# A change to a kernel

A Trainium2 kernel in Tile. Each change is traced through the code before it is run; then its result is given, and at the end why.

## The inputs

From the reference program:

~~~python
D_MODEL = 1024
BATCH = 1
SEQ = 1024
DEPTH = 1
DEC_BATCH = 8
DEC_SEQ = 8
PAST_LEN = 4096
PAGE_SIZE = 128
HEAD_DIM = 64
ATTN_W = D_MODEL // 2
CONV_W = D_MODEL // 4
POOL_W = D_MODEL - ATTN_W - CONV_W
MIX_W = ATTN_W + CONV_W + POOL_W
N_Q_HEADS = ATTN_W // HEAD_DIM
N_KV_HEADS = 2
Q_PER_KV = N_Q_HEADS // N_KV_HEADS
KV_W = N_KV_HEADS * HEAD_DIM
N_BRANCH = 3
CONV_HEADS = CONV_W // HEAD_DIM
CONV_K = 3
CONV_BUF = CONV_K - 1
POOL_WINDOWS = (2, 4, 8, 16)
POOL_GROUPS = len(POOL_WINDOWS)
POOL_GW = POOL_W // POOL_GROUPS
POOL_BUF = max(POOL_WINDOWS) - 1
CMP_BLOCK = 32
CMP_STRIDE = 16
SLC_BLOCK = 64
N_SLC = 16
WINDOW = 512
SLC_QBLOCK = 64
WIN_QBLOCK = 128
FFN_HIDDEN = -(-(8 * D_MODEL) // (3 * 256)) * 256
IN_WIDTHS = (ATTN_W,) + (KV_W,) * 6 + (N_Q_HEADS * N_BRANCH,) + (CONV_W,) * 3 + (POOL_W,)
IN_W = sum(IN_WIDTHS)
IN_SPLITS = tuple(np.cumsum(IN_WIDTHS)[:-1].tolist())
EPS = 1e-6
NEG = -1e30
FORCE = 1e4
ATTN_SCALE = HEAD_DIM ** -0.5
~~~

The reference program's inputs, by name, type and shape:

~~~text
x_prompt: float32 [1, 1024, 1024]
x_sample: float32 [8, 8, 1024]
cache_nsa_kv: float32 [1, 320, 128, 4, 2, 64]
state_win_kv: float32 [1, 8, 512, 2, 2, 64]
state_conv: float32 [1, 8, 2, 256]
state_pool: float32 [1, 8, 15, 256]
page_table: int32 [8, 32]
c_prompt: float32 [1, 1024]
c_sample: float32 [8, 1024]
norm_mix: float32 [1, 1024]
norm_ffn: float32 [1, 1024]
w_ada: float32 [1, 1024, 6144]
b_ada: float32 [1, 6144]
w_in: float32 [1, 1024, 2328]
w_out: float32 [1, 1024, 1024]
q_norm: float32 [1, 64]
k_norm: float32 [1, 3, 64]
cmp_pe: float32 [1, 2, 32, 64]
cmp_w1: float32 [1, 2, 2048, 64]
cmp_w2: float32 [1, 2, 64, 64]
conv_w: float32 [1, 3, 256]
conv_bias: float32 [1, 256]
pool_w: float32 [1, 4, 64, 64]
pool_scale: float32 [1, 256]
w_up: float32 [1, 1024, 5632]
w_down: float32 [1, 2816, 1024]
~~~

## The kernel

This version passes the check below. Parts that the changes do not touch are left out, as marked.

~~~python
from contextlib import ExitStack
import concourse.bass as bass
import concourse.tile as tile
from concourse import mybir
from concourse._compat import with_exitstack
F32 = mybir.dt.float32
F32R = mybir.dt.float32r
BF16 = mybir.dt.bfloat16
I32 = mybir.dt.int32
AF = mybir.ActivationFunctionType
OP = mybir.AluOpType
AX = mybir.AxisListType
PSUM = bass.MemoryType.PSUM
DRAM = bass.MemoryType.DRAM
P = 128
D = 1024
KT = D // P
SEQ = 1024
NB = 8
NT = 8
NS = NB * NT
T = SEQ + NS
CHUNKS = [(0, 384), (384, 384), (768, 320)]
HALF = 272
QUARTERS = [(HALF * c, HALF) for c in range(4)]
PRODUCTS = (4, 5, 2, 1, 3, 7, 6)
DOWN = ((1, 2), (3, 4), (5, 6), (7, 8), (9,), (0, 10))
# ... lines 28 to 34 left out
NPOOL = 320
# ... lines 36 to 40 left out
EARLY = 3
PACE = 0.5
EPS = 1e-6
ORDER = ["q0", "q1", "q2", "q3", "ks", "kw", "kc", "vc", "cg0", "ch0", "bg0", "cg1", "ch1", "bg1", "p0", "p1"]
# ... lines 45 to 55 left out
class Kernel:
# ... lines 57 to 62 left out
    def use(self, eng, cost, ready=0.0, table=None):
        if table is not None and table != self.table:
            self.table = table
            cost += 1.3
        self.t[eng] = max(self.t[eng], ready) + cost
        return self.t[eng]
    def spawn(self, prio, gen):
        self.tasks.append([prio if callable(prio) else lambda: prio, 0.0, gen])
# ... lines 71 to 83 left out
    def hold(self, test):
        n = 0
        while not test():
            n += 1
            assert n < 100000
            yield self.t["pe"] + 0.25
# ... lines 90 to 95 left out
    def give(self, tag, t):
        self.free[tag].append(t)
    def bank_of(self, tag):
        while not self.free[tag] or min(self.free[tag]) > self.t["pe"]:
            yield self.ready(tag)
        return self.take(tag)
# ... lines 102 to 123 left out
    def mm3(self, out, a, b, start, stop, chain=False):
        self.mm(out, a[0], b[0], start, False, chain)
        self.mm(out, a[0], b[1], False, False, chain)
        return self.mm(out, a[1], b[0], False, stop, chain)
# ... lines 128 to 134 left out
    def combine(self, out, a, b, op, n, ready=0.0, eng=None):
        cost = {"dve": 0.06 + n * 0.00107, "pool": 0.06 + n * 0.0023}
        if eng is None:
            eng = min(cost, key=lambda e: max(self.t[e], ready) + cost[e])
        (self.nc.vector if eng == "dve" else self.nc.gpsimd).tensor_tensor(out, a, b, op=op)
        return self.use(eng, cost[eng], ready) + 0.1
    def split(self, hi, lo, src, n, ready=0.0, eng="dve"):
# ... lines 142 to 153 left out
    def pool(self, name, side="right", **kw):
        return self.tc.tile_pool(name=name, bufs=1, side=side, reuse_waits="tile", **kw)
    def constants(self):
# ... lines 157 to 159 left out
        self.dram = self.ctx.enter_context(self.tc.tile_pool(name="dram", bufs=1, space=DRAM))
        def load(name, shape, dt=F32):
            t = c.tile(shape, dt, name="c_" + name)
            nc.gpsimd.dma_start(t, i[name])
            return t
        self.pt = c.tile([1, NB * PAGES], I32, name="pt")
        nc.sync.dma_start(self.pt, i["ptab"])
        self.load = load
# ... lines 168 to 183 left out
    def constants2(self):
        nc, c, load = self.nc, self.c, self.load
# ... lines 186 to 194 left out
        self.mod = c.tile([P, 6, KT, 9], F32, name="mod")
# ... lines 196 to 232 left out
    def constants3(self, c):
        nc = self.nc
        with self.pool("ctmp") as tp:
# ... lines 236 to 274 left out
            hi = tp.tile([P, 8], F32, name="hi")
# ... lines 276 to 288 left out
    def ada_rounds(self, pool, rs, bufs, eng, tag, margin=0.0):
        nc = self.nc
        steps = [(r, kq) for r in rs for kq in range(4)]
        W = {}
        def load(i):
            if i < len(steps):
                r, kq = steps[i]
                W[i] = []
                for g in range(4):
                    t = pool.tile([P, 2, 256], F32, name="wada", bufs=bufs)
                    self.ada_load = eng.dma_start(t, self.i["wada"][r * 4 + g, :, kq * 2:kq * 2 + 2, :])
                    W[i].append(t)
                W[i].append(self.use("dma", 2.9, self.t["pe"]) + 2.5)
            self.ada_loaded = i + 1
# ... lines 303 to 337 left out
    def square_sum(self, pool, ss, x, k, n, ready, width=384, eng="dve"):
        nc = self.nc
        sq = ss if k == 0 else pool.tile([P, width], F32, name="n_t", bufs=3)
        nc.scalar.activation(sq[:, :n], x, AF.Square)
        r = self.use("act", 0.09 + n * 0.00084, ready, table="silu")
        if k:
            r = self.combine(ss[:, :n], ss[:, :n], sq[:, :n], OP.add, n, r, eng)
        return r + 0.1
    def norm_load(self, c, x):
        c0, n = CHUNKS[c]
        self.x_load = self.nc.sync.dma_start(x, self.i["xT"][:, :, c0:c0 + n])
        return x, self.use("dma", n * 4096 / 380e3, self.t["pe"]) + 2.0
    def norm_scale(self, pool, c, rs, x, r, tag="b"):
# ... lines 351 to 354 left out
        if c == 2:
            ss = pool.tile([P, 384], F32, name="n_ss")
# ... lines 357 to 422 left out
        acc = yield from self.bank_of("b")
# ... lines 424 to 491 left out
        src = uv.rearrange("p v (n g c) -> p v g n c", g=2, c=8)
# ... lines 493 to 503 left out
    def compress_prompt(self, pool):
        nc = self.nc
        yield from self.hold(lambda: self.cmp_done == EARLY)
        raw = self.stream_tile()
        dst = raw.rearrange("p n (v k g c) -> p v g n k c", v=2, k=KT, g=2)
        src = self.kcv[:, :, 0:SEQ].rearrange("p v (n c k q) -> p v q n k c", n=8, c=8, k=KT)
# ... lines 510 to 578 left out
    def weights(self, pool, srcs, bufs=2, raw_bufs=2, lo_eng="dve"):
        nc = self.nc
        st = {"l": 0, "s": 0, "g": 0, "raw": {}, "hl": {}}
        def load():
            i = st["l"]
            if i < len(srcs):
                t = pool.tile([P, D], F32, name="w_raw", bufs=raw_bufs)
                nc.sync.dma_start(t, srcs[i])
                st["raw"][i] = (t, self.use("dma", 1.45, self.t["pe"]) + 2.0)
                st["l"] += 1
        def split():
            i = st["s"]
            if i < len(srcs):
# ... lines 592 to 594 left out
                hi = pool.tile([P, D], F32R, name="w_hi", bufs=bufs)
                lo = pool.tile([P, D], F32R, name="w_lo", bufs=bufs)
# ... lines 597 to 608 left out
        acc = self.bank()
# ... lines 610 to 613 left out
    def token_loads(self):
        for half in range(2):
            raw = self.stream_tile().rearrange("p a b -> p (a b)")[:, 0:1120].rearrange("p (k m) -> p k m", k=4)
            self.nc.sync.dma_start(raw, self.i["wtok"][:, half * 4:half * 4 + 4])
            self.wt_raw.append((raw, self.use("dma", 1.5, self.t["pe"]) + 2.0))
    def token_part(self, pool, h):
        nc = self.nc
        hi = pool.tile([P, KT, 280], F32R, name="wt_hi")
        lo = pool.tile([P, KT, 280], F32R, name="wt_lo")
        yield from self.hold(lambda: self.wt_raw)
        for half, (raw, at) in enumerate(self.wt_raw):
# ... lines 625 to 647 left out
    def head_norm(self, pool, out, acc, n, gain, tag="b", done=None):
# ... lines 649 to 665 left out
    def conv_steps(self, pool, j):
# ... lines 667 to 696 left out
        def bg(ch, acc):
# ... lines 698 to 700 left out
            nc.gpsimd.dma_start(self.mix_d[:, 4 + j, c0:c0 + n], ys[ch][:, :n])
        return cg, ch_, bg
    def pooling_steps(self, pool, j):
# ... lines 704 to 710 left out
        E = L + NB * 23
# ... lines 712 to 715 left out
        def step(ch, acc):
            c0, n = CHUNKS[ch]
            np_ = min(n, SEQ - c0)
            nc.scalar.activation(e[:, 15 + c0:15 + c0 + np_], acc[:, :np_], AF.Copy)
            if np_ < n:
                nc.scalar.activation(es[:, :, 15:], acc[:, np_:n].rearrange("p (b t) -> p b t", t=NT), AF.Copy)
            r = self.use("act", 0.3 + n * 0.00083, self.t["pe"])
            if ch == 2:
                self.spawn(0, finish(r))
        def finish(r):
# ... lines 726 to 742 left out
            for g, sg in enumerate((s, s2)):
# ... lines 744 to 747 left out
                nc.vector.tensor_tensor(f[r_], f[r_], e[r_, 15:31], op=OP.subtract)
                nc.vector.scalar_tensor_tensor(e[r_, 15:], sg[r_, 15:], iw, e[r_, 15:], op0=OP.mult, op1=OP.subtract)
                nc.vector.tensor_copy(e[r_, 15:31], f[r_])
            yield self.use("dve", 4.0) + 0.3
            for c0, n in CHUNKS:
# ... lines 753 to 757 left out
                y = pool.tile([P, 384], F32, name="py")
                nc.scalar.activation(y[:, :n], m[:, :n], AF.Copy, scale=self.poolsc[:, j:j + 1])
                self.use("act", 0.22 + n * 0.001, self.t["pe"])
                nc.scalar.dma_start(self.mix_d[:, 6 + j, c0:c0 + n], y[:, :n])
            self.pooled += 1
        return step
    def input_projection(self, h):
        nc = self.nc
        yield from self.hold(lambda: self.ada_loaded >= 8)
        zp_ = self.pool("zout", "left")
        zp = zp_.__enter__()
        self.vt = zp.tile([P, 9, 256], F32, name="vt_")
        self.gates = zp.tile([P, 9, 24], F32, name="gates")
        self.vcp = zp.tile([64, P], F32, name="vcp")
# ... lines 772 to 778 stand in the diff
        self.ada_pool = self.ada2.__enter__()
        with self.pool("z", "left") as z, self.pool("hn") as hn:
            load, split, get = self.weights(z, [self.i["win"][ORDER.index(n)] for n in order], raw_bufs=2, bufs=2)
            def tiles(names, step):
                for nm in names:
                    w = get()
                    load()
# ... lines 786 to 794 left out
            def qk(nm, ch, acc, c0, n):
# ... lines 796 to 801 left out
                self.spawn(0, self.head_norm(hn, out, acc, n, gain, done=done))
            load()
            load()
            split()
            self.spawn(0.5, self.late_ada())
            with self.pool("pre") as pp:
                self.spawn(0.6, self.up_weights_ahead(pp, 0))
                yield from tiles(["kc", "vc"], kcv)
                yield from self.hold(lambda: self.formed == 1)
            nc.gpsimd.dma_start(self.o["kcvcT"], self.kcv)
            z0 = self.z_steps
            self.spawn(lambda: 0.9 if self.octets <= PACE * (self.z_steps - z0) else 1.5, self.compress_more())
# ... lines 814 to 818 left out
            with self.pool("pooling") as pl:
                self.pooled = 0
                for j, names in ((0, ["ks"]), (1, ["kw"])):
# ... lines 822 to 824 left out
                    yield from self.hold(lambda: self.pooled > j)
            with self.pool("pre") as pp:
                self.spawn(0.6, self.up_weights_ahead(pp, 1))
                yield from tiles(["q0", "q1", "q2", "q3"], qk)
                yield from self.hold(lambda: self.formed == 2)
            yield from self.hold(lambda: self.prompt_at and self.heads == 18 and 5 in self.ada_at)
        self.ada2.__exit__(None, None, None)
    def up_weights_ahead(self, pool, j):
        nc = self.nc
        raw = pool.tile([P, 2, D], F32, name="p_raw")
        for x in range(2):
            nc.sync.dma_start(raw[:, x], self.i["wup"][j, x])
        at = self.use("dma", 2.9, self.t["pe"]) + 2.0
        src = self.up_operands(raw[:, 0], raw[:, 1])
        last = None
        for y, x in enumerate(PRODUCTS):
# ... lines 841 to 843 left out
            if len(src[x]) == 3:
                v = t[:, 1].bitcast(F32)
                at = self.combine(v, *src[x], 512, at, "pool")
# ... lines 847 to 863 left out
    def prompt_attention(self, pool):
        units = [(j, half, br) for j in range(8) for half in range(2) for br in ("slc", "win")]
        self.acc = None
        yield self.stacks_at
        for u, (j, half, br) in enumerate(units):
            if half == 0 and br == "slc":
                if j:
                    self.query_parts(self.query_pool, j)
            yield from self.hold(lambda: self.v_done >= u - 1)
# ... lines 873 to 878 stand in the diff
        nc, qs = self.nc, self.qs
        nc_ = 8 * j + 7
        ns = (j + 1) * P
        w0 = max(0, j - 4) * P
        nw = ns - w0
        zc = self.m_cmp[:, 56 - 8 * j:56 - 8 * j + nc_]
        if br == "slc":
            kj, off = 0, (0 if j < 7 else 64)
            seg = [(1, 64 - off, ns)] + ([(0, 0, nc_)] if j < 7 else [])
            lo, hi, mask, m0 = off, 64 + ns, self.m_slc, SEQ - ns - 64
        else:
            kj, off = 1, 64 + w0
            seg = [(2, 0, nw)] + ([(0, nw, nc_)] if j == 7 else [])
            lo, hi = 64 + w0, 64 + ns
            mask, m0 = (self.m_edge, -64 - w0) if j >= 4 else (self.m_slc, SEQ - ns - 64)
        cut = [lo, hi] if hi - lo <= 512 else [lo, lo + (hi - lo + 127) // 128 * 64, hi]
# ... lines 895 to 905 left out
        Pt = pool.tile([P, 4, SEQ], F32, name="P", bufs=2)
        ready = 0.0
        K = self.K[kj]
        for hl in range(2):
# ... lines 910 to 912 left out
            for x, (pieces, parts) in enumerate(banks):
                S = []
                for g in range(2):
                    S.append((yield from self.bank_of("S")))
                def score(g, a, p0, n, z):
                    s = slice(64 * g, 64 * g + 64)
                    return self.mm(S[g][:, p0:p0 + n], qs[z == 2][s, r], K[z == 1][s, a:a + n], z == 0, z == 2)
                self.together([lambda v=(g, *piece, z): score(*v) for piece in pieces for z in range(3) for g in (1, 0)])
                for g in range(2):
                    t[g] = self.t["pe"] + 0.1
                    for (y, col, p0, n, mk) in parts:
                        z = x if y == 0 else 0
                        nc.vector.tensor_tensor_reduce(out=Pt[:, 2 * g + hl, col:col + n], in0=S[g][:, p0:p0 + n], in1=mk,
# ... lines 926 to 928 left out
                    self.give("S", t[g])
# ... lines 930 to 949 left out
        self.spawn(0, self.values(pool, u, j, half, br, Pt, seg, ready + 0.1))
    def values(self, pool, u, j, half, br, Pt, seg, ready):
# ... lines 952 to 963 left out
        yield from self.hold(lambda: self.v_done == u)
        if br == "slc":
            self.acc = yield from self.bank_of("a")
# ... lines 967 to 1010 left out
        self.v_done = u + 1
# ... lines 1012 to 1025 left out
    def sample_select(self, pool, p, st):
# ... lines 1027 to 1038 left out
        S = yield from self.bank_of("S")
# ... lines 1040 to 1134 left out
    def sample_attention(self, pool):
# ... lines 1136 to 1143 left out
        for u in range(36):
            p, x = divmod(u, 9)
            st = sts[p]
            if x == 0 and p < 3:
                if p > 0:
                    yield from self.hold(lambda: self.combined >= p)
                self.spawn(1, self.sample_select(pool, p + 1, sts[p + 1]))
            yield from self.hold(lambda: "at" in st and u in self.loads and self.u_done >= u - 1)
            kv, at, src = self.loads.pop(u)
            yield max(at, st["at"])
            S = yield from self.bank_of("S")
            for b2 in range(2):
                self.mm(S[self.rows(b2), 0:512], self.qb[:, 2 * p + b2], kv[:, b2, :, 0:P], True, True)
# ... lines 1157 to 1159 left out
            if x < 8:
                i1 = st["bias"][:, 8 * x:8 * x + 8][:, :, None].to_broadcast([P, 8, 64])
                nc.vector.tensor_tensor_reduce(out=v(e), in0=v(S[:, 0:512]), in1=i1, scale=-1.0, scalar=3e38,
                                               op0=OP.add, op1=OP.min, accum_out=st["nm"][:, nx:nx + 1])
            else:
                nc.vector.tensor_tensor_reduce(out=e, in0=S[:, 0:512], in1=self.m_win, scale=-1.0, scalar=3e38,
                                               op0=OP.add, op1=OP.min, accum_out=st["nm"][:, nx:nx + 1])
            t = self.use("dve", 0.63, self.t["pe"] + 0.1)
            self.give("S", t)
# ... lines 1169 to 1171 left out
            self.spawn(2, self.sample_values(pool, u, st, kv, e, nx, t + 0.2, src))
            yield 0.0
    def sample_values(self, pool, u, st, kv, e, nx, ready, src):
        yield ready
        tr = yield from self.bank_of("S")
# ... lines 1177 to 1180 left out
        self.give("S", r)
        yield r
        o = yield from self.bank_of("a")
# ... lines 1184 to 1187 left out
        self.give("a", self.evac(st["part"][:, nx], o[:, 0:P], P))
# ... lines 1189 to 1191 left out
        if u % 9 == 8:
            yield from self.hold(lambda: self.u_done >= u + 1)
            yield from self.sample_combine(pool, st, u // 9)
    def sample_combine(self, pool, st, p):
# ... lines 1196 to 1198 left out
        ds_ = pool.tile([P, 4], F32, name="cs", bufs=2)
# ... lines 1200 to 1217 left out
        tr = yield from self.bank_of("S")
# ... lines 1219 to 1225 left out
        self.give("S", self.use("dve", 0.4, self.t["pe"]))
        nc.sync.dma_start(self.mix_d[:, 0:4, SEQ + 16 * p:SEQ + 16 * p + 16],
                            mo.rearrange("p r b t -> p r (b t)"))
        self.combined = p + 1
    def attention(self, ap, kp_, opened):
        self.masks(ap)
        self.use("dve", 1.0)
        yield from self.key_stacks()
        self.query_parts(ap, 0)
        with self.tc.issue_after(self.last_scale.ins):
            self.constants3(ap)
# ... lines 1237 to 1242 stand in the diff
        share = lambda: 1.9 + 0.4 * (self.cmp_done - EARLY) / (NB - EARLY)
        self.spawn(share, self.compress(cp, batches, 0))
# ... lines 1245 to 1250 stand in the diff
        nc.vector.scalar_tensor_tensor(out[:, :np_], acc[:, :np_], gate[:, m, 0:1], x[:, :np_], op0=OP.mult, op1=OP.add)
        if np_ < n:
            r = lambda a: a[:, np_:n].rearrange("p (b t) -> p b t", t=NT)
            tmp = pool.tile([P, NB, NT], F32, name="r_t", bufs=2)
            nc.vector.tensor_tensor(tmp, r(acc), gate[:, m, 1:9][:, :, None].to_broadcast([P, NB, NT]), op=OP.mult)
            nc.vector.tensor_tensor(r(out), r(x), tmp, op=OP.add)
        return self.use("dve", 0.13 + np_ * 0.00104 + (0.27 if np_ < n else 0), self.t["pe"] + 0.1)
    def halves(self, a):
        return a.rearrange("p (k m) -> p k m", m=P)
    def piece(self, pool, src, ready, eng="dve", names=("w_hi", "w_lo"), bufs=9):
        hi = pool.tile([P, 512], F32R, name=names[0], bufs=bufs)
        lo = pool.tile([P, 512], F32R, name=names[1], bufs=bufs)
        v = (lambda a: a) if len(src.shape) == 2 else self.halves
        r = self.split(v(hi), v(lo), src, 512, ready, eng)
        return hi, lo, r
    def weight_load(self, pool, src):
        t = pool.tile([P, D], F32, name="w_raw", bufs=3)
        self.nc.sync.dma_start(t, src)
# ... lines 1269 to 1276 stand in the diff
            if todo:
                raw.append(self.weight_load(wp, self.i["wout"][todo.pop(0)]))
        def split():
# ... lines 1280 to 1291 stand in the diff
                c, k0, t, at = mx.pop(0)
                for k in range(2):
                    hi = pool.tile([P, HALF], F32R, name="mh", bufs=17)
                    lo = pool.tile([P, HALF], F32R, name="ml", bufs=17)
                    r = self.split(hi, lo, t[:, k], HALF, at)
                    parts[c, k0 + k] = (hi, lo, r)
                fetch()
        fetch()
        load()
        for _ in range(3):
            fetch()
        load()
# ... lines 1304 to 1316 stand in the diff
                w = ws.pop(0)
                load()
                for c in cs:
                    yield max(w[0][2], parts[c, 0][2])
                    acc = self.bank()
                    for k in range(KT):
                        wk = [self.halves(a)[:, k % 4] for a in w[k // 4][:2]]
                        self.mm3(acc[:, :HALF], wk, parts[c, k][:2], k == 0, k == KT - 1)
                    if c == cs[-1]:
                        split()
                    xv = x1["at"](c, m)
                    r = self.residual(xv, acc[:, :HALF], m, c * HALF, HALF, self.mod[:, 2], xv, nt)
                    nc.sync.dma_start(self.x1_d[:, m, c * HALF:c * HALF + HALF], xv)
# ... lines 1330 to 1337 stand in the diff
        nc = self.nc
        c0, n = QUARTERS[ch]
        np_ = min(n, SEQ - c0)
        yield ready
        yield from self.hold(lambda: ch < 2 or self.products >= 3 * (ch - 2) + 1)
        m = yield from self.bank_of("b")
        self.mm(m[:, :n], self.mean_d, ss, True, True)
        rs = nt.tile([P, HALF], F32, name="n_rs")
        nc.scalar.activation(rs, m[:, :n], AF.Sqrt, bias=self.eps[:, 0:1])
        r = self.use("act", 0.4, self.t["pe"], table="sqrt")
        self.give("b", r)
        nc.vector.reciprocal(rs, rs)
        yield self.use("dve", n * 0.0066 + 0.1, r) - 0.5
        s, sh = self.s2, self.mod[:, 3]
        for x in range(KT):
            k = x // 2 + x % 2 * 4
            t = x1["at"](ch, k)
            nc.vector.tensor_tensor(t, t, rs, op=OP.mult)
            r = self.use("dve", n * 0.00107 + 0.06)
            if np_ < n:
                v = t[:, np_:n].rearrange("p (b t) -> p b t", t=NT)
                nc.vector.tensor_tensor(v, v, s[:, k, 1:9][:, :, None].to_broadcast([P, NB, NT]), op=OP.mult)
                nc.vector.tensor_tensor(v, v, sh[:, k, 1:9][:, :, None].to_broadcast([P, NB, NT]), op=OP.add)
                r = self.use("dve", 0.3)
            nc.scalar.activation(t[:, :np_], t[:, :np_], AF.Identity, scale=s[:, k, 0:1], bias=sh[:, k, 0:1])
            self.h2_at[ch, k] = self.use("act", 0.22 + n * 0.001, r)
            if x % 2:
                yield self.t["dve"] - 1.0
        self.n2_done += 1
    def operands(self, pool, nt, p, i, x1, H):
        if p:
            hi, lo = [pool.tile([P, 7, HALF], F32R, name=f"b_{x}{i}") for x in ("hi", "lo")]
            hi, lo = [[a[:, y] for y in range(7)] for a in (hi, lo)]
        else:
            if i == 0:
                self.first = [[pool.tile([P, 4, HALF], F32R, name=f"b_{x}{y}") for x in ("hi", "lo")] for y in range(7)]
            hi, lo = [[self.first[y][x][:, i] for y in range(7)] for x in range(2)]
        at = [self.h2_at[2 * p + c, i + 4 * h] for h in range(2) for c in range(2)]
        yield max(at) - 1.0
        B = {(h, c): x1["at"](2 * p + c, i + 4 * h) for h in range(2) for c in range(2)}
        B11, B12, B21, B22 = B[0, 0], B[0, 1], B[1, 0], B[1, 1]
        src = {4: (B21, B11, OP.subtract), 5: (B22,), 2: (B11,), 1: (B11, B22, OP.add), 3: (B12, B22, OP.subtract),
               7: (B21, B22, OP.add), 6: (B11, B12, OP.add)}
        H[p, i] = (hi, lo)
        for y, x in enumerate(PRODUCTS):
            t, r = src[x][0], max(at)
            if len(src[x]) == 3:
                t = nt.tile([P, HALF], F32, name="b_t", bufs=3)
                r = self.combine(t, *src[x], HALF, r)
            self.op_at[p] = self.split(hi[y], lo[y], t, HALF, r)
# ... lines 1388 to 1390 left out
    def up_operands(self, ra, rb):
        A11, A12 = ra[:, 0:512], ra[:, 512:1024]
        A21, A22 = rb[:, 0:512], rb[:, 512:1024]
        return {4: (A22,), 5: (A11, A12, OP.add), 2: (A21, A22, OP.add), 1: (A11, A22, OP.add), 3: (A11,),
                7: (A12, A22, OP.subtract), 6: (A21, A11, OP.subtract)}
    def unit_weights(self, wp, n, raw, out):
        nc = self.nc
        while n not in raw:
            yield 0.0
        if isinstance(raw[n], int):
            for y in range(7):
                parts = [wp.tile([P, 512], F32R, name=nm, bufs=9) for nm in ("w_hi", "w_lo")]
                for x in range(2):
                    nc.sync.dma_start(parts[x].bitcast(F32), self.w_d[raw[n], :, y, x])
                out.append((*parts, self.use("dma", 1.45, self.t["pe"]) + 2.0))
                yield
            return
        (ra, ta), (rb, tb) = raw[n]
        src = self.up_operands(ra, rb)
        for x in PRODUCTS:
            t, r = src[x][0], max(ta, tb)
            if len(src[x]) == 3:
                t = wp.tile([P, 512], F32, name="w_s", bufs=2)
                r = self.combine(t, *src[x], 512, r)
            out.append(self.piece(wp, t, r))
# ... lines 1416 to 1468 left out
    def down_operands(self, pool, j, p, g, r):
# ... lines 1470 to 1474 left out
        T = {}
        def form(x, a, b):
            u, v = {5: ("A", 0), 6: ("A", 1), 7: ("C", 0), 4: ("C", 1)}[x]
            if v == 0:
                T[u] = pool.tile([P, 2, HALF], F32, name="f_T", bufs=2)
# ... lines 1480 to 1504 left out
    def ffn(self, wp, fp, H, state, ahead):
# ... lines 1506 to 1512 left out
        raw = {}
        def load(n):
            if n < len(runs):
                j = runs[n][0]
                raw[n] = j if j < AHEAD_W else tuple(self.weight_load(wp, self.i["wup"][j, x]) for x in range(2))
        load(0)
        W = []
# ... lines 1520 to 1524 left out
        for n, (j, ps) in enumerate(runs):
# ... lines 1526 to 1549 left out
            W = nxt
            if n == NH // 2:
                self.tc.keep_in_program_order(self.nc.sync.dma_start(self.o["winKV"], self.i["swinKV"]))
    def down_weights(self, group, h, pool, names, bufs, out):
        nc = self.nc
        src = self.i["wdown"].rearrange("(k z) p d -> z p k d", z=2)
        ks, q = group
        R, at = [], 0.0
# ... lines 1558 to 1567 left out
        def combine(t, a, b, op, r):
            if t is None:
                t = view(self.wts.tile([P, 512], F32, name="w_s", bufs=2))
            return t, self.combine(t, a, b, op, n, r, "pool")
        s1, r1 = combine(None, A21, A22, OP.add, at)
        s2, r2 = combine(None, s1, A11, OP.subtract, r1)
        for x in (1, 2, 6, 5, 4, 7, 3):
            t, r = {1: (A11, at), 2: (A12, at), 4: (A22, at), 6: (s2, r2)}.get(x, None) or ((s1, r1) if x == 5 else (s3, r3) if x == 7 else (s2, r2))
            hi = pool().tile([P, 512], F32R, name=names[0], bufs=bufs)
            lo = pool().tile([P, 512], F32R, name=names[1], bufs=bufs)
# ... lines 1578 to 1584 left out
    def down_tokens(self, pool, steps, out):
        raw, todo = [], [v for v in steps if v[2] == len(DOWN) - 1]
        def load(n):
            for ks, q, e, p, x in todo[:n]:
                t = self.dp.tile([P, 2, HALF], F32, name="g_raw", bufs=3)
                self.nc.sync.dma_start(t[:, p:], self.g_r[:, p, STORED[x], p:])
                raw.append((t, self.use("dma", 0.75 - 0.37 * p, self.t["pe"]) + 2.0))
            del todo[:n]
# ... lines 1593 to 1621 left out
    def down_plan(self):
        groups = [(slice(g[0], g[-1] + 1, max(1, g[-1] - g[0])), len(g)) for g in DOWN]
# ... lines 1624 to 1639 left out
    def down_step(self, d, v):
        groups, W, G, plan, tok = d
# ... lines 1642 to 1652 left out
    def down_run(self, d, dp):
        nc = self.nc
        groups, W, G, plan, tok = d
# ... lines 1656 to 1662 left out
        def x1_load():
            for h, c in x1q[:2]:
                n = min(HALF, SEQ - c * HALF)
                self.x_first = nc.sync.dma_start(x2[c][:, 4 * h:4 * h + 4, :n],
                                                 self.x1_d[:, 4 * h:4 * h + 4, c * HALF:c * HALF + n])
# ... lines 1668 to 1670 left out
        last = len(groups) - 1
        def done(m, c):
            t = x2[c][:, m]
            if c == 3:
                v = t[:, n3:].rearrange("p (b t) -> p b t", t=NT)
                nc.vector.tensor_tensor(v, v, self.mod[:, 5, m, 1:9][:, :, None].to_broadcast([P, NB, NT]), op=OP.mult)
# ... lines 1677 to 1679 left out
        for e, (_, q) in enumerate(groups):
            for h in range(2):
                for p in range(2):
                    bank, part = {}, {}
                    if e == 1 and h == p == 0:
                        with self.tc.issue_after(self.last_share.ins):
                            nc.scalar.dma_start(xs, self.x1_d[:, :, SEQ:])
                    for x in DOWN_PRODUCTS:
                        for i in range(2):
# ... lines 1689 to 1694 left out
                            for z in range(q):
                                s = slice(256 * z + P * i, 256 * z + P * i + P)
                                self.mm3(acc, (w[0][:, s], w[1][:, s]), (g[0][:, z], g[1][:, z]), new and z == 0,
                                         z == q - 1, not new)
                            ma, mb, c0, c1 = 4 * h + i, 4 * h + 2 + i, 2 * p, 2 * p + 1
                            add = lambda m, c, v: self.combine(x2[c][:, m], x2[c][:, m], v[0], OP.add, HALF, v[1], "pool")
# ... lines 1701 to 1722 left out
                            while plan and plan[0][0] <= slot:
                                with self.tc.issue_after(self.last_share.ins) if slot < 42 else ExitStack():
                                    self.down_step(d, plan.pop(0)[1])
                            yield 0.0
    def tail(self):
# ... lines 1728 to 1734 left out
        wp = self.wts = wt_.__enter__()
        p0_ = self.pool("p0")
        p0 = p0_.__enter__()
        nt_ = self.pool("nt")
        nt = nt_.__enter__()
        xb_ = [self.pool(f"x1b{i}") for i in range(4)]
        xb = {}
        for i in reversed(range(4)):
            pool = xb_[i].__enter__()
            xb[i] = pool.tile([P, 2, 2, HALF], F32, name="x1b")
        xa_ = self.pool("x1a")
        xa = xa_.__enter__()
        xa = [xa.tile([P, KT, HALF], F32, name=f"x1a{c}") for c in range(2)]
# ... lines 1748 to 1754 stand in the diff
            yield from self.hold(lambda: self.n2_done >= 2)
            for i in range(4):
                yield from self.operands(p0, nt, 0, i, x1, H)
            xa_.__exit__(None, None, None)
            state["p0"] = True
        self.spawn(0.5, first_pair())
        with self.pool("out", "left") as op:
            yield from self.output_projection(wp, op, nt, x1, None)
        f_ = self.pool("ffn", "left")
        fp = f_.__enter__()
        p1_ = []
        def second_pair():
            yield from self.hold(lambda: self.n2_done >= 4 and state["p0"])
            for i in range(4):
                p1_.append(self.pool(f"p1{i}", "left"))
                pool = p1_[-1].__enter__()
                yield from self.operands(pool, nt, 1, i, x1, H)
# ... lines 1772 to 1774 left out
            self.gs = p1_[-1].__enter__()
            state["p1"] = True
        self.spawn(0.5, second_pair())
        d = self.down_plan()
        self.d_w = {}
        opened = []
        def close():
            p0_.__exit__(None, None, None)
            opened.append(self.pool("down_g"))
            self.d_tok = self.down_tokens(opened[0].__enter__(), d[4], d[2])
        state["close"] = close
        def down_first():
            plan = d[3]
            while plan and plan[0][0] <= 0:
# ... lines 1789 to 1791 left out
                self.down_step(d, plan.pop(n)[1])
# ... lines 1793 to 1802 left out
        opened[0].__exit__(None, None, None)
        wt_.__exit__(None, None, None)
    def front(self, h):
# ... lines 1806 to 1808 left out
        def begin(pool, c, x):
            rs = pool.tile([P, 384], F32, name="n_rs", bufs=2)
            xs[c] = self.norm_load(c, x())
            self.spawn(0.4 + 0.1 * c, self.norm_scale(pool, c, rs, *xs[c]))
            self.spawn(0.4 + 0.1 * c, self.modulate(c, xs[c][0], h[c][0], h[c][1], self.h_at[c]))
        with self.pool("norm") as np_:
            with self.pool("ada") as ap:
# ... lines 1816 to 1819 left out
                x1 = self.kv.rearrange("p v t -> p (v t)")[:, 0:KT * CHUNKS[1][1]]
                with self.tc.issue_after(self.ada_load.ins):
                    begin(np_, 1, lambda: x1.rearrange("p (k t) -> p k t", k=KT))
# ... lines 1823 to 1826 left out
            with self.pool("norm2") as n2:
                with self.tc.issue_after(self.ada_load.ins):
                    begin(n2, 2, lambda: n2.tile([P, KT, CHUNKS[2][1]], F32, name="x2"))
                self.x_loaded = True
                yield from self.hold(lambda: len(self.h_done) == 3)
    def build(self):
        nc = self.nc
        self.ada_at = {}
        self.h_at = [[0.0] * KT for _ in CHUNKS]
# ... lines 1836 to 1842 stand in the diff
        self.octets = self.z_steps = 0
        self.h_done = set()
        self.cmp_done = self.heads = self.v_done = self.u_done = 0
        self.ada_done = self.x_loaded = False
        self.ada_loaded = 0
        self.wt_raw = []
        self.tok_last = None
        self.constants()
        st_ = self.pool("stream", "left")
        self.stream = st_.__enter__()
        cp_ = self.pool("cmp", "left")
        self.cp = cp = cp_.__enter__()
        kp_ = self.pool("kv")
        kp = kp_.__enter__()
        self.kv = kp.tile([P, 4, T], F32, name="kv_")
        self.ksw, self.kcv = self.kv[:, 0:2], self.kv[:, 2:4]
        self.kcp = kp.tile([P, 64], F32, name="kcp")
        hp_ = self.pool("h")
        hp = hp_.__enter__()
# ... lines 1862 to 1867 stand in the diff
        self.post_free = True
        self.constants2()
        self.pool_counts()
        early = lambda: 0.9 if self.octets * 30 < EARLY * 4 * self.z_steps else 2
        self.run((1, self.front(h)), (1, self.input_projection(h)), (early, self.compress(cp, range(EARLY), 1)))
        hp_.__exit__(None, None, None)
        self.psum_phase("ps_s", {"S": 6, "a": 2})
        self.cmp_tags = ("S", "a")
        with self.pool("att", "left") as ap:
            self.K = [[ap.tile([P, 64 + SEQ], F32R, name=f"k{x}{j}") for x in "hl"] for j in range(2)]
            with ExitStack() as opened:
                self.run((0, self.attention(ap, kp_, opened)), (3, self.sample(opened, cp, range(EARLY, NB))))
        for p in self.zout:
            p.__exit__(None, None, None)
# ... lines 1882 to 1888 stand in the diff
        self.gs = None
        self.forming = []
        self.stores = []
        self.steps = 0
        self.run((1, self.tail()))
        self.ps_ctx.__exit__(None, None, None)
# ... lines 1895 to 1897 left out
def layout(inp):
# ... lines 1899 to 1904 left out
    x = np.concatenate([f["x_prompt"][0], f["x_sample"].reshape(NS, D)], 0)
    d["xT"] = feat(x.T)
    cc = np.concatenate([f["c_prompt"], f["c_sample"], np.zeros((23, D), np.float32)], 0)
    d["cT"] = feat(cc.T)
# ... lines 1909 to 1913 left out
    d["kgain"] = c(np.tile(f["k_norm"][0], (1, 2)).T)
# ... lines 1915 to 1925 left out
    d["win"] = c(np.stack([feat(t).reshape(P, D) for t in tiles]))
# ... lines 1927 to 1930 left out
    d["wout"] = c(wo.reshape(KT, P, KT, P).transpose(2, 1, 0, 3)).reshape(KT, P, D)
    d["wup"] = c(f["w_up"][0].reshape(KT, P, 2, NH, P).transpose(3, 2, 1, 0, 4)).reshape(NH, 2, P, D)
    d["wdown"] = c(f["w_down"][0].reshape(NH, P, D))
# ... lines 1934 to 1937 left out
    for kv in range(2):
        order = (0, 1) if kv == 0 else (1, 0)
        u.append(np.concatenate([w1[kv, o].transpose(1, 2, 0, 3).reshape(P, 8, 64) for o in order], -1))
# ... lines 1941 to 1945 left out
    d["convb"] = c(f["conv_bias"][0].reshape(2, P).T)
    d["poolw"] = c(f["pool_w"][0])
    d["poolsc"] = c(f["pool_scale"][0].reshape(2, P).T)
    pool = f["cache_nsa_kv"][0]
    raw = pool[:, :, 0:2].reshape(NPOOL, 8, 8, 2, 2, 2, 64)
    raw = raw.transpose(0, 3, 6, 4, 2, 5, 1).reshape(NPOOL, P, 256)
    d["cacheA"] = c(raw)
# ... lines 1953 to 1956 left out
    kT = sw[:, :, 0].reshape(NB, 4, P, P).transpose(0, 3, 1, 2)
    vv = sw[:, :, 1].reshape(NB, 4, P, P).transpose(0, 2, 1, 3)
    d["swinKV"] = c(np.concatenate([kT, vv], 3))
    d["sconvT"] = c(f["state_conv"][0].reshape(NB, 2, 2, P).transpose(3, 2, 0, 1))
    d["spoolT"] = c(f["state_pool"][0].reshape(NB, 15, 2, P).transpose(3, 2, 0, 1))
    d["ptab"] = c(f["page_table"].reshape(1, NB * PAGES))
    return d
def unlayout(r):
    import numpy as np
    c = np.ascontiguousarray
    y = r["yT"].transpose(2, 1, 0).reshape(T, D)
# ... lines 1968 to 1970 left out
    kv = np.stack([kcvc[:, 0], kcvc[:, 1], kskw[:, 0], vt[:, :P]], 1).reshape(T, 4, 2, 64)
    win = np.stack([kskw[:, 1], vt[:, P:]], 1).reshape(T, 2, 2, 64)
    kv_ = r["winKV"]
    old = np.stack([kv_[..., :P].transpose(0, 2, 3, 1), kv_[..., P:].transpose(0, 2, 1, 3)], 3)
    old = old.reshape(NB, 512, 2, 2, 64)[:, NT:]
    ws = np.concatenate([old, win[SEQ:].reshape(NB, NT, 2, 2, 64)], 1)
    conv_s = r["convS"].transpose(2, 3, 1, 0).reshape(NB, 2, 256)
# ... lines 1978 to 2006 left out
~~~

## The check

Each version is built for the chip and then run in the instruction-level simulator with its race detector on. The run must end, and the outputs must be finite and agree with the reference within bounds. A version can fail by a data race, a semaphore race, a deadlock, NaN or inf, wrong values, a read of memory that it has not written, or a refusal by the build. The simulator fills memory that was never written with NaN and refuses most reads of bytes that still belong to an earlier tile. Tile gives a tile its slot at its first write; tiles of one tag take their slots in the order in which the code first writes them, while other ready work may be reordered; a deadlock over slots is found when the kernel is built.

## Change 1, to the kernel above

~~~diff
--- before.py
+++ after.py
@@ -772,7 +772,8 @@
         with self.pool("tok", "left") as tp:
             yield from self.token_part(tp, h)
         zq_ = self.pool("zq", "left")
-        self.q = zq_.__enter__().tile([P, 4, T], F32, name="q")
+        self.q_pool = zq_.__enter__()
+        self.q = self.q_pool.tile([P, 4, T], F32, name="q", tag="q", bufs=1)
         self.zout = (zq_, zp_)
         order = ["kc", "vc", "cg0", "ch0", "bg0", "cg1", "ch1", "bg1", "p0", "ks", "p1", "kw", "q0", "q1", "q2", "q3"]
         self.ada2 = self.pool("ada2", "left")
@@ -873,6 +874,7 @@
             yield from self.scores(pool, u, j, half, br)
     def query_parts(self, pool, j):
         self.query_pool = pool
+        self.q_parts = j + 1
         self.qs = [pool.tile([P, 4, P], F32R, name=x, bufs=2) for x in ("qh", "ql")]
         self.split(*self.qs, self.q[:, :, j * P:(j + 1) * P], 512)
     def scores(self, pool, u, j, half, br):
@@ -1237,6 +1239,8 @@
             self.sample_setup(ap)
         self.use("dve", 5.0)
         kp_.__exit__(None, None, None)
+        ep = opened.enter_context(self.pool("early"))
+        self.spawn(3.5, self.first_projection(ep))
         pp = opened.enter_context(self.pool("prompt"))
         self.spawn(lambda: 1.8 + self.v_done / 32, self.prompt_attention(pp))
     def sample(self, opened, cp, batches):
@@ -1245,6 +1249,46 @@
         sp = opened.enter_context(self.pool("samp", "left"))
         yield self.t["dve"]
         self.spawn(lambda: 2 + 1.1 * self.u_done / 36, self.sample_attention(sp))
+    def first_projection(self, pool):
+        nc = self.nc
+        yield from self.hold(lambda: self.q_parts == NB and self.v_done >= 12)
+        mix = self.q_pool.tile([P, KT, 2, HALF], F32R, name="mix0", tag="q", bufs=1)
+        for k in range(0, KT, 4):
+            nc.sync.dma_start(mix[:, k:k + 4, 1].bitcast(F32), self.mix_d[:, k:k + 4, 0:HALF])
+        at = self.use("dma", 3.0, self.t["pe"]) + 2.5
+        raw = {}
+        def load(m):
+            if m < KT:
+                t = pool.tile([P, D], F32, name="e_raw")
+                nc.sync.dma_start(t, self.i["wout"][m])
+                raw[m] = (t, self.use("dma", 1.45, self.t["pe"]) + 2.5)
+        load(0)
+        yield at
+        for k in range(KT):
+            hi, lo = mix[:, k, 0], mix[:, k, 1]
+            src = lo.bitcast(F32)
+            nc.scalar.activation(hi, src, AF.Copy)
+            r = self.use("act", 0.09 + HALF * 0.00084, at)
+            at = self.combine(lo, src, hi.bitcast(F32), OP.subtract, HALF, r, "dve")
+            if k % 2:
+                yield at
+        for m in range(KT):
+            t, r = raw.pop(m)
+            yield r
+            ws = [self.piece(pool, self.halves(t[:, x * 512:x * 512 + 512]), r, names=("e_hi", "e_lo"), bufs=2)
+                  for x in range(2)]
+            load(m + 1)
+            xr = pool.tile([P, HALF], F32, name="e_x")
+            nc.sync.dma_start(xr, self.i["xT"][:, m, 0:HALF])
+            yield max(ws[1][2], at)
+            acc = yield from self.bank_of("S")
+            for k in range(KT):
+                w = [self.halves(a)[:, k % 4] for a in ws[k // 4][:2]]
+                self.mm3(acc[:, :HALF], w, (mix[:, k, 0], mix[:, k, 1]), k == 0, k == KT - 1)
+                if k % 2:
+                    yield 0.0
+            self.give("S", self.residual(xr, acc[:, :HALF], m, 0, HALF, self.mod[:, 2], xr, pool))
+            nc.sync.dma_start(self.x1_d[:, m, 0:HALF], xr)
     def residual(self, out, acc, m, c0, n, gate, x, pool):
         nc = self.nc
         np_ = min(n, SEQ - c0)
@@ -1269,8 +1313,8 @@
         return t, self.use("dma", 1.45, self.t["pe"]) + 2.0
     def output_projection(self, wp, pool, nt, x1, opened):
         nc = self.nc
-        groups = ((0,), (1,), (2, 3))
-        MIX = {(0, 0): 1, (0, 1): 1, (0, 2): 1, (0, 3): 1, (1, 0): 1, (1, 1): 1, (1, 2): 1, (1, 3): 1, (1, 7): 4}
+        groups = ((1,), (2, 3))
+        MIX = {(1, 0): 1, (1, 1): 1, (1, 2): 1, (1, 3): 1, (1, 7): 4}
         todo = [m for _ in groups for m in range(KT)]
         raw, ws, mx, parts = [], [], [], {}
         def load():
@@ -1280,12 +1324,12 @@
             if raw:
                 t, at = raw.pop(0)
                 ws.append([self.piece(wp, self.halves(t[:, x * 512:x * 512 + 512]), at, None) for x in range(2)])
-        order = [(c, k) for c in range(4) for k in range(0, KT, 2)]
+        order = [(c, k) for c in range(1, 4) for k in range(0, KT, 2)]
         def fetch():
             if order:
                 c, k = order.pop(0)
                 t = pool.tile([P, 2, HALF], F32, name="mixc", bufs=4)
-                (nc.sync if c == 0 else nc.scalar).dma_start(t, self.mix_d[:, k:k + 2, c * HALF:c * HALF + HALF])
+                (nc.sync if c == 1 else nc.scalar).dma_start(t, self.mix_d[:, k:k + 2, c * HALF:c * HALF + HALF])
                 mx.append((c, k, t, self.use("dma", 0.8, self.t["pe"]) + 2.2))
         def mix(n=1):
             for _ in range(n):
@@ -1304,13 +1348,22 @@
         split()
         mix(4)
         load()
-        xq = [(c, k) for c in range(4) for k in range(4)]
+        xq = [(c, k) for k in range(4) for c in (1, 0)] + [(c, k) for k in range(4) for c in (2, 3)]
         def x_load(n=2):
             for c, k in xq[:n]:
                 dst, src = x1["load"](c, k)
                 nc.scalar.dma_start(dst, src)
             del xq[:n]
-        x_load()
+        x_load(4)
+        def first_norm():
+            ss = nt.tile([P, HALF], F32, name="n_ss", bufs=2)
+            for k in range(KT):
+                while len(xq) > 14 - k // 2 * 2:
+                    yield self.t["pe"] + 0.25
+                r = self.square_sum(nt, ss, x1["at"](0, k), k, HALF, self.t["pe"], HALF, None)
+                yield r
+            self.spawn(0, self.late_norm(nt, 0, x1, ss, r + 1.0))
+        self.spawn(0, first_norm())
         for cs in groups:
             ss = {c: nt.tile([P, HALF], F32, name="n_ss", bufs=2) for c in cs}
             for m in range(KT):
@@ -1330,8 +1383,7 @@
                     r = self.square_sum(nt, ss[c], xv, m, HALF, r, HALF, None)
                     if m == KT - 1:
                         self.spawn(0, self.late_norm(nt, c, x1, ss[c], r + 1.0))
-                if m % 2 == 0:
-                    x_load()
+                x_load(1 if cs[0] == 1 else 2)
                 if mx and (cs[0], m) in MIX:
                     mix(MIX[cs[0], m])
     def late_norm(self, nt, ch, x1, ss, ready):
@@ -1748,7 +1800,8 @@
         xT = self.i["xT"].rearrange("p (h i) t -> p h i t", i=4)
         def x_load(c, i):
             if c < 2:
-                return xa[c][:, 2 * i:2 * i + 2], self.i["xT"][:, 2 * i:2 * i + 2, c * HALF:c * HALF + HALF]
+                src = self.i["xT"] if c else self.x1_d
+                return xa[c][:, 2 * i:2 * i + 2], src[:, 2 * i:2 * i + 2, c * HALF:c * HALF + HALF]
             return xb[i][:, c - 2], xT[:, :, i, c * HALF:c * HALF + HALF]
         x1 = {"load": x_load, "at": lambda c, k: xa[c][:, k] if c < 2 else xb[k % 4][:, c - 2, k // 4]}
         def first_pair():
@@ -1836,7 +1889,7 @@
         self.s_free = [0.0, 0.0]
         self.stacks_at = self.prompt_at = None
         self.combined = 0
-        self.n2_done = 0
+        self.n2_done = self.q_parts = 0
         self.psum_phase("ps_a", {"S": 2, "b": 6})
         self.cmp_tags = ("b", "b")
         self.raw = {}
@@ -1862,6 +1915,7 @@
         h = [(hp.tile([P, KT, n], F32R, name=f"h_hi{c}"), hp.tile([P, KT, n], F32R, name=f"h_lo{c}"))
              for c, (_, n) in enumerate(CHUNKS)]
         self.mix_d = self.dram.tile([P, 8, T], F32, name="mix_d")
+        self.x1_d = self.dram.tile([P, KT, T], F32, name="x1_d")
         self.w_d = self.dram.tile([AHEAD_W, P, 7, 2, 512], F32, name="w_d")
         self.formed = 0
         self.w1 = None
@@ -1882,7 +1936,6 @@
         cp_.__exit__(None, None, None)
         st_.__exit__(None, None, None)
         self.psum_phase("ps_f", {"b": 8})
-        self.x1_d = self.dram.tile([P, KT, T], F32, name="x1_d")
         self.g_d = self.dram.tile([P, 2, 7, NH // 2, 2, HALF], F32, name="g_d")
         self.g_r = self.dram.tile([P, 2, 7, 2, HALF], F32, name="g_r")
         self.hidden = {}
~~~

### Trace

1. Hunks in order.
   - `input_projection`: `q` keeps its shape and gains tag "q", bufs=1, with its pool stored as `self.q_pool`.
   - `query_parts`: sets the counter `q_parts`.
   - `attention`: opens pool "early" on the right below "prompt", and spawns a task at 3.5.
   - `first_projection`: new tile `mix0` (tag "q"); `e_raw`, `e_hi`, `e_lo`, `e_x`; one "S" bank at a time; reads `mix_d`, `wout`, `xT`; writes `x1_d[:, m, 0:HALF]`.
   - `output_projection`: chunk 0 leaves `groups`, `MIX` and `order`; `xq` is reordered; `first_norm` is added; the `x_load` cadence changes.
   - `tail`: chunk 0 of `xa` loads from `x1_d`.
   - `build`: `q_parts` starts at 0; `x1_d` is created before `w_d`.

2. Tag "q". `q` is 4*1088*4 = 17408 bytes. `mix0` is 8*2*272*4 = 17408 bytes. The single slot does not grow. Does `mix0` take it while a read of `q` is still to be written? The prompt readers are the eight `query_parts` calls. The last one (j = 7) runs at u = 28 and sets `q_parts` to 8, and the split follows in the same call without a yield. The task can then only resume after that split is in the program. `sample_setup(ap)` is called before the spawn. The body of `sample_select` is partly left out, while the printed sample scores read `self.qb`. No printed line reads `self.q` later, so the slot is released and the first DMA into `mix0` waits for that release.

3. Are columns 0..271 of `mix_d` written when `mix0` is loaded? Token 271 lies in j = 2, whose units are u = 8..11, and `v_done >= 12` covers them. At u = 28 the preceding unit's hold already forces `v_done >= 26`. Rows 4..7 come from `conv_steps` and `pooling_steps`, inside the earlier run. The reads go through the same DRAM tile, so the store-to-load dependency is recorded. The Trainium skill says DMAs on one queue are not ordered by the queue, so this rests on the completion semaphores that Tile emits.

4. In-place split of `mix0`. The DMA fills `mix[:, k:k+4, 1]` for k = 0 and 4, all eight `lo` rows. Then `hi` = Copy of `src`, and `lo` = `src` minus `hi`. Output and first input coincide element by element. Does the DVE overwrite `lo` before ACT reads it? The subtraction reads `hi`, which ACT wrote from `src`, so a true dependency orders them. Both matmul operands are finally written by engines with F32R outputs. The inputs are SBUF and start at partition 0, so the two-input DVE quadrant rule is met.

5. The m loop.
   - m = 0: `piece` twice fills both slots of `e_hi` and `e_lo`. `load(1)` reuses `e_raw` after both splits. `e_x` is loaded. 24 matmuls go into one bank, start at k = 0 and stop at k = 7. `residual` follows, then the store.
   - m = 4: the pieces wait for the matmuls of m = 3, the `e_x` load waits for the store of m = 3, and both were emitted before.
   - m = 7: `load(8)` does nothing.

   Can the sync queue block itself? `load(m+1)` waits for splits m, which wait for matmuls m-1. Those need only `mix0`, earlier pieces and an "S" bank. There is no cycle.

6. Accumulation and banks. The task yields with an open group in its "S" bank. The PSUM page's danger is a second `first_mm` in the same bank and quadrant. `bank_of` hands out a separate tile per holder, so other groups land elsewhere. Does the held bank starve `scores`, which needs two? This task asks for no second bank and gives its own back after `residual`, so five others remain. `acc` has 272 columns, within 512. The DVE reads one PSUM operand and one SBUF operand. With c0 = 0, n = 272, `np_` equals n and `r_t` is never made. `mod[:, 2]` is complete, since `input_projection` holds until `5 in self.ada_at`.

7. Space. "early" needs 4096 + 2*2048*2 + 1088 = 13376 bytes per partition. The "att", "samp" and "prompt" totals include omitted lines, so the sum cannot be formed. It lies where `kp_` (over 17408 bytes) has just been closed, but other tiles may also use that room. This stays a residual risk.

8. `output_projection` fetches: `order` has 12 entries. Four are fetched, and `mix(4)` splits all of chunk 1 and fetches chunk 2. At (1, 0..3) chunk 2 is split and chunk 3 fetched, and (1, 7) splits chunk 3. `mh` has 17 slots. Chunks 1 and 2 hold 16, and chunk 3's eight reuse those of chunk 1, whose last matmuls precede `mix(4)` at m = 7. `todo` has 16 weights for 16 rows.

9. `xq`: `x_load(4)` gives (1,0),(0,0),(1,1),(0,1). After m = 0..3 come (1,2),(0,2),(1,3),(0,3). After m = 4..7 come (2,0),(3,0),(2,1),(3,1). Row m = 4 of chunk 1 needs (1,2), present since m = 0. m = 6 needs (1,3), present since m = 2. In group (2, 3), m = 2 needs (2,2),(3,2), loaded after m = 0; m = 3 needs those loaded after m = 1. All close.

10. `first_norm` guard: k = 0 needs len <= 14 (two popped, (0,0) in). k = 2 needs 12 (four, (0,1)). k = 4 needs 10 (six, (0,2)). k = 6 needs 8 (eight, (0,3)). No row is squared before its load. Every load reads `x1_d` rows 2i, 2i+1, written in step 5.

11. Slots under the norms. `n_ss` has two: chunk 0 and chunk 1. Chunks 2 and 3 need both released by their mean matmuls, and no mean matmul depends on the later sums. `n_rs` has one slot. The norm of chunk 0 starts around m = 5 of group (1,), so chunk 1's `rs` may be emitted before the last reader of chunk 0's. Is that a cycle? Chunk 0's remaining `tensor_tensor(t, t, rs)` depend only on its own `rs` and `xa[0]`, not on chunk 1's. They are ready work and can be scheduled ahead of the waiting write. A deadlock would need a strict emission order on the DVE, which no printed line imposes here; this is the weakest closure.

12. Downstream. `late_norm(0)` passes its hold since ch < 2, and `n2_done >= 2` is reached by chunks 0 and 1. `down_run` reads `x1_d` columns 0..271 unnormalised, which is what the early store holds, because normalisation alters only `xa[0]`. `zout` closes after the attention run, in which other spawned tasks must also finish. `x1_d` is now created before its first store.

13. Weighing. No certain fault was found. The riskiest new access is the DMA into `mix0` over `q`, closed by `self.q_parts == NB` and the slot release. What remains is the unseen SBUF total and the single `n_rs` slot. The forecast is that the version passes.

Verdict before the run: it passes the check (chance of passing: 77 in 100).

### Result

The version passed the check. It also gave the right result on a Trainium2 chip.

## Why change 1 passed

A near version read memory that it had not written, or went out of bounds:

~~~text
RuntimeError: Attempt to read data for sbuf tensor x1a1_10892 (id: 885) accessed memory that's potentially conflicting with
  - unit_10170 (line 1124, id: 816)
~~~

From that version to this one:

~~~diff
--- before.py
+++ after.py
@@ -1349,5 +1349,5 @@
         mix(4)
         load()
-        xq = [(c, k) for c in range(4) for k in range(4)]
+        xq = [(c, k) for k in range(4) for c in (1, 0)] + [(c, k) for k in range(4) for c in (2, 3)]
         def x_load(n=2):
             for c, k in xq[:n]:
@@ -1355,9 +1355,9 @@
                 nc.scalar.dma_start(dst, src)
             del xq[:n]
-        x_load()
+        x_load(4)
         def first_norm():
             ss = nt.tile([P, HALF], F32, name="n_ss", bufs=2)
             for k in range(KT):
-                while len(xq) > 14 - k // 2:
+                while len(xq) > 14 - k // 2 * 2:
                     yield self.t["pe"] + 0.25
                 r = self.square_sum(nt, ss, x1["at"](0, k), k, HALF, self.t["pe"], HALF, None)
@@ -1384,5 +1384,5 @@
                     if m == KT - 1:
                         self.spawn(0, self.late_norm(nt, c, x1, ss[c], r + 1.0))
-                x_load(2 if m % 2 == 0 or cs[0] == 1 else 0)
+                x_load(1 if cs[0] == 1 else 2)
                 if mx and (cs[0], m) in MIX:
                     mix(MIX[cs[0], m])
~~~

The weakest place is the load of the residual rows in `output_projection`. `first_projection` now does chunk 0, so chunk 1 leads `groups`, and its `m = 0` residual reads `x1["at"](1, 0)`, which is `xa[1][:, 0]`. Only load (1,0) fills that row.

The near version kept `xq` in chunk order and called `x_load()`, which popped (0,0) and (0,1). Load (1,0) is the fifth entry, popped only after `m = 1`. Rows 0 and 1 of chunk 1 were therefore read with no load before them in the program. The message names `x1a1`, the tile `xa[1]`, and `unit_10170`, whose bytes were still there; that the reader was this residual is likely.

Here `xq` alternates `for c in (1, 0)` and `x_load(4)` issues (1,0), (0,0), (1,1), (0,1). One pop per row follows: (1,2) after `m = 0` and (1,3) after `m = 2`, ahead of rows 4 and 6.

The new order moves (0,2) to sixth place and (0,3) to eighth, so the guard had to become `14 - k // 2 * 2`: six popped for `k = 4`, eight for `k = 6`. The old guard would have let `k = 4` through after four pops (not run).

The rule comes from the message and the code: Tile orders a read only after a write that the code has already issued.

The trace in hindsight. Steps 9 and 10 decided it: their pop counts recount correctly, and they close the near version's fault, though step 13 ranks `mix0` over `q` as riskier. One statement is false. Step 8: "chunk 3's eight reuse those of chunk 1". `mh` has 17 slots and chunks 1 and 2 take 16, so one is free and seven are reused. The conclusion stands. The pass settles the SBUF total of step 7 and the single `n_rs` slot of step 11, which was closed on a guess about the scheduler. Steps 2, 3 and 6 rested partly on left-out lines: other readers of `q`, the `mix_d` stores, and when `mod[:, 2]` is filled.

To carry over. When a change removes the first group from a loop fed by a prefetch queue, recount the pops before each first read, and recount every guard that infers readiness from the queue's length after its order changes.
